# A change to a kernel

A Trainium2 kernel in raw Bass. Each change is traced through the code before it is run; then its result is given, and at the end why.

## The inputs

From the reference program:

~~~python
D_MODEL = 1024
BATCH = 1
SEQ = 256
DEPTH = 2
HEAD_DIM = 64
FOX_HEADS = 4
SB_HEADS = 4
MLA_HEADS = 4
MLA_Q_RANK = 256
MLA_KV_RANK = 128
MLA_NOPE_DIM = 64
MLA_ROPE_DIM = 32
MLA_V_DIM = 128
ROPE_THETA = 10000.0
BLOCK_Q = 128
FOX_W = FOX_HEADS * HEAD_DIM
SB_W = SB_HEADS * HEAD_DIM
MLA_W = MLA_HEADS * MLA_V_DIM
MIX_W = FOX_W + SB_W + MLA_W
IN_SPLITS = (FOX_W, FOX_W, FOX_W, FOX_HEADS, SB_W, SB_W, SB_W, MLA_Q_RANK, MLA_KV_RANK, MLA_ROPE_DIM)
IN_W = sum(IN_SPLITS)
PEER_HEADS = 8
PEER_NKEYS = 128
PEER_EXPERTS = PEER_NKEYS * PEER_NKEYS
PEER_QDIM = 128
PEER_TOPK = 16
TOKEN_CHUNK = 128
PLE_DIM = 256
EPS = 1e-6
kernel_name = "hymba_fox_stickbreak_mla_peer_trunk"
_drawn_inputs = setup_inputs
def setup_inputs(seed: int = 0) -> dict:
    key = jax.random.key(seed)
    ks = jax.random.split(key, 24)
    f32 = jnp.float32
    def normal(k, shape, scale):
        return jax.random.normal(k, shape, f32) * scale
    def gain(k, shape):
        return 1.0 + 0.02 * jax.random.normal(k, shape, f32)
    return {
        "x": normal(ks[0], (BATCH, SEQ, D_MODEL), 1.0),
        "p": normal(ks[1], (DEPTH, BATCH, SEQ, PLE_DIM), 1.0),
        "positions": jnp.broadcast_to(jnp.arange(SEQ, dtype=jnp.int32), (BATCH, SEQ)),
        "norm_mix_g": gain(ks[2], (DEPTH, D_MODEL)),
        "w_in": normal(ks[3], (DEPTH, D_MODEL, IN_W), D_MODEL ** -0.5),
        "b_forget": jax.random.uniform(ks[4], (DEPTH, FOX_HEADS), f32, 1.0, 5.0),
        "mla_q_norm_g": gain(ks[5], (DEPTH, MLA_Q_RANK)),
        "w_uq": normal(ks[6], (DEPTH, MLA_Q_RANK, MLA_HEADS * (MLA_NOPE_DIM + MLA_ROPE_DIM)), MLA_Q_RANK ** -0.5),
        "mla_kv_norm_g": gain(ks[7], (DEPTH, MLA_KV_RANK)),
        "w_ukv": normal(ks[8], (DEPTH, MLA_KV_RANK, MLA_HEADS * (MLA_NOPE_DIM + MLA_V_DIM)), MLA_KV_RANK ** -0.5),
        "mix_out_norm_g": gain(ks[9], (DEPTH, MIX_W)),
        "w_o": normal(ks[10], (DEPTH, MIX_W, D_MODEL), MIX_W ** -0.5),
        "norm_ffn_g": gain(ks[11], (DEPTH, D_MODEL)),
        "peer_w_query": normal(ks[12], (DEPTH, D_MODEL, PEER_HEADS * PEER_QDIM), D_MODEL ** -0.5),
        "peer_sub_keys": normal(ks[13], (DEPTH, PEER_HEADS, 2, PEER_NKEYS, PEER_QDIM // 2), (PEER_QDIM // 2) ** -0.5),
        "peer_u": normal(ks[14], (DEPTH, PEER_EXPERTS, D_MODEL), D_MODEL ** -0.5),
        "peer_v": normal(ks[15], (DEPTH, PEER_EXPERTS, D_MODEL), PEER_HEADS ** -0.5),
        "w_ple": normal(ks[16], (DEPTH, PLE_DIM, D_MODEL), PLE_DIM ** -0.5),
        "ple_norm_g": gain(ks[17], (DEPTH, D_MODEL)),
        "w_ple_gate": normal(ks[18], (DEPTH, D_MODEL, D_MODEL), D_MODEL ** -0.5),
        "final_norm_g": gain(ks[19], (D_MODEL,)),
    }
def setup_inputs(seed=0):
    import zlib
    import numpy as np
    out = dict(_drawn_inputs(seed))
    spreads = {}
    factors = {'mla_q_norm_g': 2.987, 'ple_norm_g': 24.427, 'final_norm_g': 8.086}
    for name, (base, spread) in spreads.items():
        noise = np.random.default_rng([zlib.crc32(name.encode()), seed]).standard_normal(out[name].shape)
        drawn = base * np.exp(spread * noise) if base else spread * noise
        out[name] = __import__('jax').numpy.asarray(drawn.astype(out[name].dtype))
    for name, factor in factors.items():
        out[name] = (out[name] * factor).astype(out[name].dtype)
    return out
~~~

## The kernel

This version passes the check below. Parts that the changes do not touch are left out, as marked.

~~~python
from contextlib import ExitStack
import numpy as np
import concourse.bass as bass
from concourse import mybir
ALU = mybir.AluOpType
ACT = mybir.ActivationFunctionType
AX_X = mybir.AxisListType.X
F32 = mybir.dt.float32
I32 = mybir.dt.int32
U32 = mybir.dt.uint32
P = 128
D = 1024
KT = D // P
SEQ, TILES, DEPTH = 256, 2, 2
STEPS = DEPTH * TILES
HEADS, HD = 4, 64
NOPE, ROPE, VD = 64, 32, 128
QK = NOPE + ROPE
QR, KVR = 256, 128
FOX_SCALE, MLA_SCALE = HD ** -0.5, QK ** -0.5
IN_W = 3 * 256 + 4 + 3 * 256 + QR + KVR + ROPE
EPS = 1e-6
PH, NKEY, TOPK = 8, 128, 16
EXPERTS = NKEY * NKEY
PAIRS = PH * TOPK
RING = 8
WRING, WSLOT = 3, 2048
HELD = KT // 2 + 1
KEPT = WRING
OUT_HELD = KT // 2 - 1
NEG = -1e30
HALF = ROPE // 2
C_ID, C_LE, C_GT, C_STRICT, C_LATER, C_BLOCK, C_FREQ, C_IOTA, C_ONE = 0, 128, 256, 384, 512, 640, 704, 720, 736
C_W = 737
HALF_P, HALF_D = P // 2, D // 2
TILES_PE = [(0, 0), (1, 1), (1, 0), (0, 1)]
COPIES = len(TILES_PE)
G_MIX, G_Q, G_KV, G_OUT, G_PLE, G_W = 0, 8, 10, 11, 19, 27
IN_LOADS = [("in", k) for k in range(KT)]
REST_LOADS = [("out", k) for k in range(OUT_HELD)]
EMBED_LOADS = [("gate", k) for k in range(KT // 2)]
CHUNKS, CHUNK_HEADS = 4, PH // 4
CHUNK_PAIRS = CHUNK_HEADS * TOPK
def layer_tile(s):
    return s // TILES, s % TILES
def weight_order():
    order = [(kind, k, 0) for kind, k in REST_LOADS] + [("ple", 0, 0)]
    for w in range(STEPS):
        if w >= 1:
            order += [(kind, k, w - 1) for kind, k in EMBED_LOADS
                      if w < STEPS - 1 or k < KEPT]
        if w + 1 < STEPS:
            order += [(kind, k, w + 1) for kind, k in (IN_LOADS if w >= 1 else []) + REST_LOADS]
    return order
SLAB = 2.4
FRONT = [5] + [SLAB] * KT
LEAVE = [2, 2, 3]
HOPS = [2, 2, 2, 3, 3, 4, 4, 4, 3, 2.5, 2, 2, 1.5, 1.5]
REST = HOPS + [SLAB] * (KT // 2) + [5] + [SLAB] * (KT // 2) + [3]
CHOOSE = [2.3] * 6
EMBED = [3] + [SLAB] * 4
def window_turns(w):
    turns = CHOOSE * (CHUNKS - 1) if w == 0 else EMBED
    if w + 1 < STEPS:
        return turns + (FRONT + LEAVE if w >= 1 else []) + REST + CHOOSE * CHUNKS + [2]
    return turns + [2, 2, 96]
def gate_heads(s, c):
    if s == 0:
        return slice(c * CHUNK_HEADS, (c + 1) * CHUNK_HEADS)
    return slice(0, PH) if c == CHUNKS - 1 else None
class Shares:
    def __init__(self, stream, step):
        self.stream, self.step, self.turns, self.n, self.sent = stream, step, window_turns(step), 0, 0
    def __call__(self):
        self.n += 1
        assert self.n <= len(self.turns)
        a, b = self.sent, round(PAIRS * sum(self.turns[:self.n]) / sum(self.turns))
        if self.n < len(self.turns):
            b = max(a, b - self.stream.behind)
        self.sent = b
        self.stream(self.step, a, b)
class Stream:
    def __init__(self, body, behind=0):
        self.body, self.behind = body, behind
    def __call__(self, step, a, b):
        for k in range(a, b):
            self.body(step, k)
def walk(stream, parts):
    def nothing():
        pass
    ahead = parts["ahead"]
    parts["front"](0, ahead)
    parts["leave"](0, ahead)
    parts["rest"](0, ahead)
    parts["choose"](0, 0, ahead)
    parts["leave"](1, nothing)
    for w in range(STEPS):
        parts["begin"](w)
        turn = Shares(stream, w)
        if w == 0:
            for c in range(1, CHUNKS):
                parts["choose"](0, c, turn)
        if w >= 1:
            parts["lift"](w - 1)
            parts["embed"](w - 1, turn)
        if w + 1 < STEPS:
            if w >= 1:
                parts["front"](w + 1, turn)
                parts["leave"](w + 1, turn)
            parts["rest"](w + 1, turn)
            for c in range(CHUNKS):
                parts["choose"](w + 1, c, turn)
        else:
            turn()
            parts["finish"](0)
            turn()
            parts["lift"](w)
        assert turn.n == len(turn.turns) - 1
        turn()
    parts["begin"](STEPS)
    parts["embed"](STEPS - 1, nothing)
    parts["finish"](1)
def trunk(nc, x, p_t, pos, gains, forget_b, ffn_g, final_g, w_in, w_latent, w_out, w_query, keys,
          rows, w_ple, w_gate, consts, out):
    with ExitStack() as ctx:
        def sb(name, shape, dt=F32):
            return ctx.enter_context(nc.sbuf_tensor(name, shape, dt))
        def sem(name):
            return ctx.enter_context(nc.semaphore(name))
        ring = sb("ring", [P, RING, 2 * D])
        wring = sb("wring", [P, WRING, WSLOT])
        h = sb("h", [P, TILES, D])
        hT = sb("hT", [P, KT, P])
        y = sb("y", [P, D])
        xc = sb("xc", [P, 2, D])
        wa = sb("wa", [P, 2048])
        wb = sb("wb", [P, 2048])
        cst = sb("cst", [P, C_W])
        gn = sb("gn", [P, DEPTH, G_W])
        fb = sb("fb", [P, DEPTH, HEADS])
        row_gain = sb("row_gain", [P, D])
        held = sb("held", [P, HELD, WSLOT])
        held_latent = sb("held_latent", [P, 6 * 256])
        held_keys = sb("held_keys", [P, PH * NKEY])
        lifts = sb("lifts", [P, TILES, D])
# ... lines 146 to 160 left out
        FT = sb("FT", [P, SEQ])
        peak = sb("peak", [P, 2, HEADS])
        den = sb("den", [P, 2, HEADS])
        ffn_r = sb("ffn_r", [P, 2])
        ssq = sb("ssq", [P, 3])
        inv = sb("inv", [P, 4, 3])
# ... lines 167 to 170 left out
        gate = sb("gate", [P, 2, PAIRS])
        ids = sb("ids", [P, 2, PAIRS], I32)
        table_spare = sb("table_spare", [P, 1])
        pre = sb("pre", [P, RING])
        gel = sb("gel", [P, RING])
        act_w = sb("act_w", [P, RING])
        diag = sb("diag", [P, RING, HALF_P])
        acc = ctx.enter_context(nc.psum_tensor("acc", [P, 2, 512], F32))
        bank = [ctx.enter_context(nc.psum_tensor(f"bank{i}", [P, 512], F32)) for i in range(6)]
        ident = cst[:, C_ID:C_ID + P]
# ... lines 181 to 186 left out
        block_id = cst[:, C_BLOCK:C_BLOCK + HALF_P]
# ... lines 188 to 206 left out
        best_i = part_i[:, 1]
        pT = (lifts[:, 1, 0:2 * SEQ].rearrange("p (a s) -> p a s", a=2), kTf[:])
        hT_next = xc[:, 1, :].rearrange("p (k c) -> p k c", k=KT)
        queryT = y[:, :].rearrange("p (h c) -> p h c", h=PH)
        def rows_of(r):
            return slice(r * HALF_P, (r + 1) * HALF_P)
        def cols_of(c):
            return slice(c * HALF_D, (c + 1) * HALF_D)
        def score(hp):
            hd, half = divmod(hp, 2)
            return bank[4 * half + hd // 4][:, hd % 4 * P:hd % 4 * P + P]
# ... lines 218 to 223 left out
        row_gain_in = sem("row_gain_in")
        held_in = [sem(f"held_in{i}") for i in range(HELD)]
        lift_read = sem("lift_read")
# ... lines 227 to 236 left out
        row_used = sem("row_used")
# ... lines 238 to 240 left out
        dve_done = sem("dve_done")
        act_done = sem("act_done")
# ... lines 243 to 247 left out
        hT_ready = sem("hT_ready")
# ... lines 249 to 288 left out
        gate_half = sem("gate_half")
        sig_ready = sem("sig_ready")
        result_ready = sem("result_ready")
        stored = sem("stored")
        def leave_banks(s):
            return (bank[2], bank[3]) if s == 1 else (bank[0], bank[1])
        def out_banks(s):
            b = ((1, 3), (4, 0), (5, 2)) if s == 0 else ((2, 3), (4, 5), (0, 1))
            return [([bank[i] for i in pair], slab) for pair, slab in zip(b, (0, 1, 3))]
        order = weight_order()
        block = ctx.enter_context(nc.Block())
        def wait_products(eng, kind, s, last=KT):
            eng.wait_ge(weight_used, 1 + max(n for n, (a, k, b) in enumerate(order) if (a, b) == (kind, s) and k <= last))
        def front_banks(s):
            return [acc[:, 0, :], acc[:, 1, :], acc[:, 0, :], acc[:, 1, :]] if s == 1 else [b[:, :] for b in bank[2:6]]
        def waiter(eng):
            seen = {}
            def next_of(s, n=1):
                seen[s.name] = seen.get(s.name, 0) + n
                eng.wait_ge(s, seen[s.name])
            return next_of
        @block.sync
        def _(sp):
            def load(dst, src, s):
                sp.dma_start(dst, src).then_inc(s, 16)
            load(h[:, 0, :], x[0:P, :], x_in[0])
            load(cst[:], consts, consts_in)
# ... lines 316 to 331 left out
            def slab(i):
                return held[:, i, :].rearrange("p (a n) -> p a n", a=2)
            def load_p(l):
                load(pT[l], p_t[l * 2 * P:(l + 1) * 2 * P, :].rearrange("(a p) s -> p a s", p=P), pT_in[l])
            for n, (kind, k, s) in enumerate(order):
# ... lines 337 to 358 left out
                if (kind, k, s) == ("gate", 2, STEPS - 2):
                    sp.wait_ge(query_ready, 2 * STEPS)
                    load_p(1)
                    load(slab(0), source["ple"](l, 0), held_in[0])
# ... lines 363 to 366 left out
                else:
                    dst = wring[:, n % WRING, 0:src.shape[1]]
                sp.dma_start(dst, src).then_inc(weight_in[n % WRING], 16)
                if n == WRING - 1:
                    load(row_gain[:], ffn_g[0].partition_broadcast(P), row_gain_in)
            sp.wait_ge(ids_ready, CHUNKS * STEPS)
            load(row_gain[:], final_g.partition_broadcast(P), row_gain_in)
            for t in range(TILES):
                for c in range(2):
                    sp.wait_ge(result_ready, 2 * t + c + 1)
                    cols = slice(c * 512, (c + 1) * 512)
                    sp.dma_start(out[t * P:(t + 1) * P, cols], (y, wa[:, D:])[t][:, cols]).then_inc(stored, 16)
            sp.wait_ge(stored, 16 * 2 * TILES)
        @block.gpsimd
        def _(pool):
            for n in range(STEPS * PAIRS):
                w, k = divmod(n, PAIRS)
                if k % CHUNK_PAIRS == 0:
                    pool.wait_ge(ids_ready, n // CHUNK_PAIRS + 1)
                if n < RING:
                    pool.wait_ge(slab_used, n + 1)
                else:
                    pool.wait_ge(row_used, n - RING + 1)
                pool.indirect_dma_start(
                    out=ring[:, n % RING, :], out_offset=None, in_=rows,
                    in_offset=bass.IndirectOffsetOnAxis(ap=ids[:, w % 2, k:k + 1], axis=0),
                ).then_inc(row_in[n % RING], 16)
        @block.tensor
        def _(pe):
            next_of = waiter(pe)
            used = [0]
            def weights(ahead_by=0):
                n = used[0] + ahead_by
                pe.wait_ge(weight_in[n % WRING], 16 * (n // WRING + 1))
                return wring[:, n % WRING, :]
            def release(last):
                used[0] += 1
                last.then_inc(weight_used, 1)
            def experts(step, k):
                n = step * PAIRS + k
                j = n % RING
                pe.wait_ge(diag_ready, n + 1)
                for r, c in TILES_PE:
                    last = pe.matmul(acc[rows_of(c), r, :], diag[rows_of(r), j, :], ring[rows_of(r), j, D:][:, cols_of(c)],
                                     start=False, stop=True, skip_group_check=True)
                last.then_inc(row_used, 1)
            def begin(w):
                if w == STEPS:
                    return
                if w >= 1:
                    pe.wait_ge(acc_read, COPIES * w)
                else:
                    next_of(heads_ready, 2)
                for r, c in TILES_PE:
                    pe.matmul(acc[rows_of(c), r, :], block_id[rows_of(r), :], h[rows_of(r), w % 2, cols_of(c)],
                              start=True, stop=True, skip_group_check=True)
            def turn_half(src, half):
                for k in range(half * KT // 2, (half + 1) * KT // 2):
                    last = pe.transpose(bank[half][:, k % 4 * P:k % 4 * P + P], src[:, k * P:(k + 1) * P], ident)
                last.then_inc(turned, 1)
            def turn_rows(src):
                for half in range(2):
                    turn_half(src, half)
# ... lines 430 to 456 left out
            def turn_probs(s, src):
                l, t = layer_tile(s)
                next_of(probs_ready, HEADS)
                for kt in range(t + 1):
                    for hd in range(HEADS):
                        last = pe.transpose(bank[2 + kt][:, hd * P:(hd + 1) * P], src[:, hd, kt * P:(kt + 1) * P], ident)
                last.then_inc(probs_turned, 1)
            def weigh(s, dst, src, v, width):
                l, t = layer_tile(s)
                for hd in range(HEADS):
                    for kt in range(t + 1):
                        last = pe.matmul(dst[:, hd * width:(hd + 1) * width], src[:, kt, hd * P:(hd + 1) * P],
                                         v(kt, hd), start=(kt == 0), stop=(kt == t))
                last.then_inc(attended, 1)
# ... lines 471 to 528 left out
            def turn_group(g):
                next_of(group_in)
                for k in (2 * g, 2 * g + 1):
                    last = pe.transpose(bank[5][:, k * P:(k + 1) * P], y[:, k * P:(k + 1) * P], ident)
                last.then_inc(group_turned, 1)
# ... lines 534 to 666 left out
            def products(l, t, w, b):
                for c in range(2):
                    for k in range(2):
                        last = pe.matmul(b[c][:, :], pT[l][:, k, t * P:(t + 1) * P],
                                         w[:, k * D + c * 512:k * D + c * 512 + 512], start=(k == 0), stop=(k == 1))
                return last
            def choose(s, c, turn):
                if (s, c) == (0, 1):
                    next_of(latT_ready)
                    next_of(cum_copied)
                    pe.wait_ge(pT_in[0], 16)
                    products(0, 0, weights(), bank[2:4]).then_inc(lift_made, 1)
                elif (s, c) == (0, 3):
                    next_of(lift_copied, 2)
                    release(products(0, 1, weights(), bank[2:4]))
                for _ in CHOOSE:
                    turn()
            def lift(s):
                l, t = layer_tile(s)
                if l == 0:
                    return
                if s == STEPS - 2:
                    next_of(held_in[0], 16)
                    pe.wait_ge(pT_in[1], 16)
                if s == STEPS - 1:
                    pe.wait_ge(lift_read, 2)
                products(l, t, held[:, 0, :], bank[4:6])
            def embed(s, turn):
                l, t = layer_tile(s)
                for half in range(2):
                    pe.wait_ge(acc_read, COPIES * s + COPIES // 2 * (half + 1))
                    turn_half(h[:, t, :], half)
                turn()
                def gate(c, k, w):
                    for a in range(2):
                        last = pe.matmul(bank[2 + c][:, :], hT[:, 2 * k + a, :],
                                         w[:, a * D + c * 512:a * D + c * 512 + 512],
                                         start=(k == 0 and a == 0), stop=(k == KT // 2 - 1 and a == 1))
                    return last
                if s < STEPS - 1:
                    for k in range(KT // 2):
                        if k % (KT // 4) == 0:
                            next_of(hT_ready)
                        kept = l == DEPTH - 1 and k >= KEPT
                        if kept:
                            next_of(held_in[1], 16)
                        w = held[:, 1, :] if kept else weights()
                        last = gate(0, k, w)
                        if k == KT // 2 - 1:
                            last.then_inc(gate_half, 1)
                        last = gate(1, k, w)
                        if kept:
                            last.then_inc(gate_half, 1)
                        else:
                            release(last)
                        turn()
                    return
                for c in range(2):
                    for k in range(KT // 2):
                        if c == 0 and k % (KT // 4) == 0:
                            next_of(hT_ready)
                        w = wring[:, (len(order) - KEPT + k) % WRING, :] if k < KEPT else held[:, 1, :]
                        last = gate(c, k, w)
                    last.then_inc(gate_half, 1)
            walk(Stream(experts, 2), {"front": front, "leave": leave, "rest": rest, "choose": choose, "embed": embed, "lift": lift,
                                       "begin": begin, "finish": lambda t: None, "ahead": ahead})
        @block.scalar
        def _(act):
            next_of = waiter(act)
            def experts(step, k):
                n = step * PAIRS + k
                j = n % RING
                act.wait_ge(dotted, n + 1)
                act.activation(gel[:, j:j + 1], pre[:, j:j + 1], ACT.Gelu).then_inc(gelued, 1)
                act.wait_ge(gelued, n + 1)
                act.activation(act_w[:, j:j + 1], gate[:, step % 2, k:k + 1], ACT.Copy,
                               scale=gel[:, j:j + 1]).then_inc(weighted, 1)
                act.wait_ge(weighted, n + 1)
                act.activation(diag[:, j, :], block_id, ACT.Copy, scale=act_w[:, j:j + 1]).then_inc(diag_ready, 1)
            class GatedStream(Stream):
                def __call__(self, step, a, b):
                    if b > a:
                        act.wait_ge(gate_ready, CHUNKS + step if step else -(-b // CHUNK_PAIRS))
                    Stream.__call__(self, step, a, b)
            def exps(s, src, slot, scale):
                l, t = layer_tile(s)
                next_of(peak_ready)
                for hd in range(HEADS):
                    act.activation(src[:, hd, 0:(t + 1) * P], src[:, hd, 0:(t + 1) * P], ACT.Exp,
                                   bias=peak[:, slot, hd:hd + 1], scale=scale,
                                   accum_out=den[:, slot, hd:hd + 1]).then_inc(probs_ready, 1)
            def copy_probsT(s):
                l, t = layer_tile(s)
                next_of(probs_turned)
                for kt in range(t + 1):
                    act.activation(probsT[:, kt, :], bank[2 + kt][:, :], ACT.Copy).then_inc(probsT_ready, 1)
            def copy_heads(s):
                l, t = layer_tile(s)
# ... lines 765 to 774 left out
            def ahead():
                n = ahead_turn[0]
                ahead_turn[0] += 1
                if n == 1:
                    act.wait_ge(angles_ready, 2)
                    act.activation(sin[:], ang[:], ACT.Sin).then_inc(trig_ready, 1)
                    act.activation(cos[:], turns_n[:], ACT.Sin).then_inc(trig_ready, 1)
                if n == 22:
                    next_of(ahead_heads)
                    copy_heads(1)
            def front(s, turn):
                for _ in FRONT:
                    turn()
# ... lines 788 to 859 left out
            def choose(s, c, turn):
# ... lines 861 to 869 left out
                if (s, c) in ((0, 1), (0, 3)):
# ... lines 871 to 874 left out
                    for half in range(2):
                        act.activation(lifts[:, c // 2, half * 512:(half + 1) * 512], bank[2 + half][:, :],
                                       ACT.Copy).then_inc(lift_copied, 1)
            def begin(w):
                if w == 0:
                    act.activation(table_spare[:], ident[:, 0:1], ACT.Gelu).then_inc(act_done, 1)
                    next_of(act_done)
            def embed(s, turn):
                for _ in EMBED:
                    turn()
                act.activation(table_spare[:], ident[:, 0:1], ACT.Sigmoid).then_inc(act_done, 1)
                next_of(act_done)
                next_of(ple_r)
                for c in range(2):
                    if c == 0 or s >= STEPS - 2:
                        next_of(gate_half)
                    else:
                        wait_products(act, "gate", s)
                    act.activation(gate_s[:, c * 512:(c + 1) * 512], bank[2 + c][:, :], ACT.Sigmoid,
                                   scale=inv[:, 1, 0:1]).then_inc(sig_ready, 1)
            walk(GatedStream(experts, 1), {"front": front, "leave": leave, "rest": rest, "choose": choose, "embed": embed, "lift": lambda s: None,
                          "begin": begin, "finish": lambda t: None, "ahead": ahead})
        @block.vector
        def _(dve):
            next_of = waiter(dve)
            def link(ins):
                ins.then_inc(dve_done, 1)
                next_of(dve_done)
            def experts(step, k):
                n = step * PAIRS + k
                j = n % RING
                dve.wait_ge(row_in[j], (n // RING + 1) * 16)
                u = ring[:, j, 0:D]
                dve.tensor_tensor_reduce(out=u, in0=u, in1=xc[:, step % 2, :], scale=1.0, scalar=0.0,
                                         op0=ALU.mult, op1=ALU.add, accum_out=pre[:, j:j + 1]).then_inc(dotted, 1)
            def rsqrt(sizes, done=dve_done):
                n = len(sizes)
                v, g, a, b = (inv[:, i, 0:n] for i in range(4))
                for i, size in enumerate(sizes):
                    link(dve.tensor_scalar(inv[:, 0, i:i + 1], ssq[:, i:i + 1], 1.0 / size, EPS, ALU.mult, ALU.add))
                link(dve.tensor_scalar(g.bitcast(U32), v.bitcast(U32), 1, None, ALU.logical_shift_right))
                link(dve.tensor_scalar(g.bitcast(I32), g.bitcast(I32), -1.0, float(0x5f3759df), ALU.mult, ALU.add))
                for i in range(3):
                    link(dve.tensor_tensor(a, g, v, ALU.mult))
                    link(dve.scalar_tensor_tensor(out=b, in0=a, scalar=-0.5, in1=g, op0=ALU.mult, op1=ALU.mult))
                    last = dve.scalar_tensor_tensor(out=g, in0=b, scalar=1.5, in1=g, op0=ALU.add, op1=ALU.mult)
                    s = done if i == 2 else dve_done
                    last.then_inc(s, 1)
                    next_of(s)
            def squares(src, i, junk):
                link(dve.tensor_tensor_reduce(out=junk, in0=src, in1=src, scale=1.0, scalar=0.0,
                                              op0=ALU.mult, op1=ALU.add, accum_out=ssq[:, i:i + 1]))
            def norm_rows(src):
                squares(src, 0, y[:, :])
                rsqrt([D])
                dve.tensor_scalar(y[:, :], src, inv[:, 1, 0:1], None, ALU.mult).then_inc(normed, 1)
            def copy_hT(gain, hT=hT):
                for c in range(2):
                    next_of(turned)
                    src = bank[c][:, :].rearrange("p (k c) -> p k c", k=4)
                    if gain is None:
                        ins = dve.tensor_copy(hT[:, 4 * c:4 * c + 4, :], src)
                    else:
                        g = gain[:, 4 * c:4 * c + 4].unsqueeze(2).broadcast_to([P, 4, P])
                        ins = dve.tensor_tensor(hT[:, 4 * c:4 * c + 4, :], src, g, ALU.mult)
                    ins.then_inc(hT_ready, 1)
# ... lines 941 to 957 left out
            def copy_group(g, l):
                k = 2 * g
                next_of(group_turned)
                gain = gn[:, l, G_OUT + k:G_OUT + k + 2].unsqueeze(2).broadcast_to([P, 2, P])
                dve.tensor_tensor(hT[:, k:k + 2, :], bank[5][:, k * P:(k + 2) * P].rearrange("p (k c) -> p k c", k=2),
                                  gain, ALU.mult).then_inc(group_hT, 1)
            def normalised(dst, src, slot, width):
                next_of(probs_ready, HEADS)
                link(dve.reciprocal(den[:, slot, :], den[:, slot, :]))
                dve.tensor_tensor(dst, src.rearrange("p (h c) -> p h c", h=HEADS),
                                  den[:, slot, :].unsqueeze(2).broadcast_to([P, HEADS, width]),
                                  ALU.mult).then_inc(group_in, 1)
# ... lines 970 to 1005 left out
            def ahead():
                n = ahead_turn[0]
                ahead_turn[0] += 1
                if n == 1:
                    dve.wait_ge(small_in, 32)
                    angles()
                    dve.wait_ge(x_in[1], 16)
                    norm_rows(h[:, 1, :])
                if n == 4:
                    copy_hT(gn[:, 0, G_MIX:G_MIX + KT], hT_next)
# ... lines 1016 to 1224 left out
            def begin(w):
                if w == 0:
                    return
                dve.wait_ge(row_used, w * PAIRS)
                for c in range(2):
                    for r in range(2):
                        dve.tensor_copy(h[rows_of(r), (w - 1) % 2, cols_of(c)], acc[rows_of(c), r, :]).then_inc(acc_read, 1)
                dve.wait_ge(acc_read, COPIES * w)
            def embed(s, turn):
                l, t = layer_tile(s)
                turn()
                copy_hT(gn[:, l, G_PLE:G_PLE + KT])
                squares(h[:, t, :], 0, wa[:, 0:D])
                rsqrt([D], ple_r)
                for _ in EMBED[1:]:
                    turn()
                for c in range(2):
                    next_of(sig_ready)
                    g = gate_s[:, c * 512:(c + 1) * 512]
                    part = h[:, t, c * 512:(c + 1) * 512]
                    if l == 0:
                        if c == 0:
                            next_of(lift_copied, 2)
                        made = lifts[:, t, c * 512:(c + 1) * 512]
                    else:
                        made = bank[4 + c][:, :]
                    link(dve.tensor_tensor(g, g, made, ALU.mult))
                    ins = dve.tensor_tensor(part, part, g, ALU.add)
                    if s == STEPS - 2:
                        ins.then_inc(lift_read, 1)
                        next_of(lift_read)
                    else:
                        link(ins)
                    if l == DEPTH - 1:
                        squares(part, 1 + c, wa[:, c * 512:(c + 1) * 512])
            def finish(t):
                link(dve.tensor_tensor(ssq[:, 0:1], ssq[:, 1:2], ssq[:, 2:3], ALU.add))
                rsqrt([D])
                if t == 0:
                    next_of(row_gain_in, 16)
                for c in range(2):
                    cols = slice(c * 512, (c + 1) * 512)
                    dve.scalar_tensor_tensor(out=(y, wa[:, D:])[t][:, cols], in0=h[:, t, cols], scalar=inv[:, 1, 0:1],
                                             in1=row_gain[:, cols], op0=ALU.mult, op1=ALU.mult).then_inc(result_ready, 1)
            walk(Stream(experts), {"front": front, "leave": leave, "rest": rest, "choose": choose, "embed": embed, "lift": lambda s: None,
                                        "begin": begin, "finish": finish, "ahead": ahead})
def constants():
    c = np.zeros((P, C_W), np.float32)
    i = np.arange(P)
    c[:, C_ID:C_ID + P] = np.eye(P)
    c[:, C_LE:C_LE + P] = i[:, None] <= i[None, :]
    c[:, C_GT:C_GT + P] = i[:, None] > i[None, :]
    c[:, C_ONE] = 1.0
    c[:, C_STRICT:C_STRICT + P] = i[:, None] < i[None, :]
    c[:, C_LATER:C_LATER + P] = np.where(i[:, None] < i[None, :], 0.0, NEG)
    c[:, C_FREQ:C_FREQ + HALF] = np.float32(10000.0) ** (-np.arange(HALF, dtype=np.float32) / np.float32(HALF))
    c[:, C_IOTA:C_IOTA + TOPK] = np.arange(TOPK)
    c[:, C_BLOCK:C_BLOCK + HALF_P] = np.tile(np.eye(HALF_P), (2, 1))
    return c
def kernel(x, p, positions, norm_mix_g, w_in, b_forget, mla_q_norm_g, w_uq, mla_kv_norm_g, w_ukv,
# ... lines 1285 to 1288 left out
    def slabs(g):
        g = np.asarray(g)
        return g.reshape(DEPTH, -1, P)
    gains = np.concatenate([slabs(norm_mix_g), slabs(mla_q_norm_g), slabs(mla_kv_norm_g),
                            slabs(mix_out_norm_g), slabs(ple_norm_g)], axis=1)
# ... lines 1294 to 1314 left out
    for name, a in arrays.items():
        a = np.ascontiguousarray(a)
        feed["in_" + name] = a
        aps[name] = nc.dram_tensor("in_" + name, a.shape, mybir.dt.from_np(a.dtype), kind="ExternalInput").ap()
    out = nc.dram_tensor("out", (SEQ, D), F32, kind="ExternalOutput").ap()
# ... lines 1320 to 1323 left out
~~~

## The check

Each version is built for the chip and then run in the instruction-level simulator with its race detector on. The run must end, and the outputs must be finite and agree with the reference within bounds. A version can fail by a data race, a semaphore race, a deadlock, NaN or inf, wrong values, a read of memory that it has not written, or a refusal by the build. The simulator fills memory that was never written with NaN and refuses most reads of bytes that still belong to an earlier tile.

## Change 1, to the kernel above

~~~diff
--- before.py
+++ after.py
@@ -29,6 +29,8 @@
 KEPT = WRING
 OUT_HELD = KT // 2 - 1
 NEG = -1e30
+TAIL = 8
+WHOLE = PAIRS - 2 * TAIL
 HALF = ROPE // 2
 C_ID, C_LE, C_GT, C_STRICT, C_LATER, C_BLOCK, C_FREQ, C_IOTA, C_ONE = 0, 128, 256, 384, 512, 640, 704, 720, 736
 C_W = 737
@@ -74,7 +76,8 @@
     def __call__(self):
         self.n += 1
         assert self.n <= len(self.turns)
-        a, b = self.sent, round(PAIRS * sum(self.turns[:self.n]) / sum(self.turns))
+        total = PAIRS - TAIL if self.step == STEPS - 1 else PAIRS
+        a, b = self.sent, round(total * sum(self.turns[:self.n]) / sum(self.turns))
         if self.n < len(self.turns):
             b = max(a, b - self.stream.behind)
         self.sent = b
@@ -117,9 +120,7 @@
             parts["lift"](w)
         assert turn.n == len(turn.turns) - 1
         turn()
-    parts["begin"](STEPS)
-    parts["embed"](STEPS - 1, nothing)
-    parts["finish"](1)
+    parts["tail"](lambda i: stream(STEPS - 1, PAIRS - TAIL + i, PAIRS - TAIL + i + 1))
 def trunk(nc, x, p_t, pos, gains, forget_b, ffn_g, final_g, w_in, w_latent, w_out, w_query, keys,
           rows, w_ple, w_gate, consts, out):
     with ExitStack() as ctx:
@@ -207,6 +208,13 @@
         best_i = part_i[:, 1]
         pT = (lifts[:, 1, 0:2 * SEQ].rearrange("p (a s) -> p a s", a=2), kTf[:])
         hT_next = xc[:, 1, :].rearrange("p (k c) -> p k c", k=KT)
+        xc_tail = (xc[:, 0, :], lifts[:, 0, :])
+        gain_tail = lifts[:, 1, 0:512]
+        h_tail = wa[:, 0:1024].rearrange("p (r n) -> p r n", r=2)
+        result_tail = wa[:, 1024:2048].rearrange("p (r n) -> p r n", r=2)
+        sig_tail = wb[:, 0:1024].rearrange("p (r n) -> p r n", r=2)
+        ids_tail = ids[:, 0, 0:2 * TAIL]
+        gate_tail = gate[:, 0, 0:2 * TAIL]
         queryT = y[:, :].rearrange("p (h c) -> p h c", h=PH)
         def rows_of(r):
             return slice(r * HALF_P, (r + 1) * HALF_P)
@@ -289,6 +297,20 @@
         gate_half = sem("gate_half")
         sig_ready = sem("sig_ready")
         result_ready = sem("result_ready")
+        ids_tail_ready = sem("ids_tail_ready")
+        gate_tail_ready = sem("gate_tail_ready")
+        xc_tail_ready = sem("xc_tail_ready")
+        gain_tail_in = sem("gain_tail_in")
+        tail_copied = sem("tail_copied")
+        tail_turned = sem("tail_turned")
+        tail_hT = sem("tail_hT")
+        tail_squares = sem("tail_squares")
+        tail_total = sem("tail_total")
+        tail_r = sem("tail_r")
+        tail_gated = sem("tail_gated")
+        tail_sig = sem("tail_sig")
+        tail_scaled = sem("tail_scaled")
+        tail_result = sem("tail_result")
         stored = sem("stored")
         def leave_banks(s):
             return (bank[2], bank[3]) if s == 1 else (bank[0], bank[1])
@@ -371,12 +393,15 @@
                     load(row_gain[:], ffn_g[0].partition_broadcast(P), row_gain_in)
             sp.wait_ge(ids_ready, CHUNKS * STEPS)
             load(row_gain[:], final_g.partition_broadcast(P), row_gain_in)
-            for t in range(TILES):
-                for c in range(2):
-                    sp.wait_ge(result_ready, 2 * t + c + 1)
-                    cols = slice(c * 512, (c + 1) * 512)
-                    sp.dma_start(out[t * P:(t + 1) * P, cols], (y, wa[:, D:])[t][:, cols]).then_inc(stored, 16)
-            sp.wait_ge(stored, 16 * 2 * TILES)
+            for c in range(2):
+                load(gain_tail[rows_of(c), :], final_g[cols_of(c)].partition_broadcast(HALF_P), gain_tail_in)
+            for c in range(2):
+                sp.wait_ge(result_ready, c + 1)
+                sp.dma_start(out[0:P, cols_of(c)], y[:, cols_of(c)]).then_inc(stored, 16)
+            sp.wait_ge(tail_result, 1)
+            for c in range(2):
+                sp.dma_start(out[P + HALF_P:2 * P, cols_of(c)], result_tail[rows_of(c), 1, :]).then_inc(stored, 16)
+            sp.wait_ge(stored, 16 * 2 * 3)
         @block.gpsimd
         def _(pool):
             for n in range(STEPS * PAIRS):
@@ -387,9 +412,13 @@
                     pool.wait_ge(slab_used, n + 1)
                 else:
                     pool.wait_ge(row_used, n - RING + 1)
+                index = ids[:, w % 2, k:k + 1]
+                if w == STEPS - 1 and k >= WHOLE:
+                    pool.wait_ge(ids_tail_ready, 4)
+                    index = ids_tail[:, k - WHOLE:k - WHOLE + 1]
                 pool.indirect_dma_start(
                     out=ring[:, n % RING, :], out_offset=None, in_=rows,
-                    in_offset=bass.IndirectOffsetOnAxis(ap=ids[:, w % 2, k:k + 1], axis=0),
+                    in_offset=bass.IndirectOffsetOnAxis(ap=index, axis=0),
                 ).then_inc(row_in[n % RING], 16)
         @block.tensor
         def _(pe):
@@ -406,13 +435,18 @@
                 n = step * PAIRS + k
                 j = n % RING
                 pe.wait_ge(diag_ready, n + 1)
+                if step == STEPS - 1 and k >= WHOLE:
+                    r = (k - WHOLE) // TAIL
+                    for c in range(2):
+                        last = pe.matmul(acc[rows_of(c), r, :], diag[:, j, :], ring[:, j, D:][:, cols_of(c)],
+                                         start=False, stop=True, skip_group_check=True)
+                    last.then_inc(row_used, 1)
+                    return
                 for r, c in TILES_PE:
                     last = pe.matmul(acc[rows_of(c), r, :], diag[rows_of(r), j, :], ring[rows_of(r), j, D:][:, cols_of(c)],
                                      start=False, stop=True, skip_group_check=True)
                 last.then_inc(row_used, 1)
             def begin(w):
-                if w == STEPS:
-                    return
                 if w >= 1:
                     pe.wait_ge(acc_read, COPIES * w)
                 else:
@@ -688,9 +722,17 @@
                 if s == STEPS - 2:
                     next_of(held_in[0], 16)
                     pe.wait_ge(pT_in[1], 16)
-                if s == STEPS - 1:
-                    pe.wait_ge(lift_read, 2)
-                products(l, t, held[:, 0, :], bank[4:6])
+                if s < STEPS - 1:
+                    products(l, t, held[:, 0, :], bank[4:6])
+                    return
+                pe.wait_ge(lift_read, 2)
+                for r in range(2):
+                    tokens = slice(t * P + r * HALF_P, t * P + (r + 1) * HALF_P)
+                    for k in range(2):
+                        for c in range(2):
+                            pe.matmul(bank[4 + r][rows_of(c), :], pT[l][:, k, tokens],
+                                      held[:, 0, :][:, k * D + c * 512:k * D + c * 512 + 512],
+                                      start=(k == 0), stop=(k == 1), skip_group_check=True)
             def embed(s, turn):
                 l, t = layer_tile(s)
                 for half in range(2):
@@ -703,33 +745,63 @@
                                          w[:, a * D + c * 512:a * D + c * 512 + 512],
                                          start=(k == 0 and a == 0), stop=(k == KT // 2 - 1 and a == 1))
                     return last
-                if s < STEPS - 1:
-                    for k in range(KT // 2):
-                        if k % (KT // 4) == 0:
-                            next_of(hT_ready)
-                        kept = l == DEPTH - 1 and k >= KEPT
-                        if kept:
-                            next_of(held_in[1], 16)
-                        w = held[:, 1, :] if kept else weights()
-                        last = gate(0, k, w)
-                        if k == KT // 2 - 1:
-                            last.then_inc(gate_half, 1)
-                        last = gate(1, k, w)
-                        if kept:
-                            last.then_inc(gate_half, 1)
-                        else:
-                            release(last)
-                        turn()
-                    return
-                for c in range(2):
-                    for k in range(KT // 2):
-                        if c == 0 and k % (KT // 4) == 0:
-                            next_of(hT_ready)
-                        w = wring[:, (len(order) - KEPT + k) % WRING, :] if k < KEPT else held[:, 1, :]
-                        last = gate(c, k, w)
-                    last.then_inc(gate_half, 1)
+                for k in range(KT // 2):
+                    if k % (KT // 4) == 0:
+                        next_of(hT_ready)
+                    kept = l == DEPTH - 1 and k >= KEPT
+                    if kept:
+                        next_of(held_in[1], 16)
+                    w = held[:, 1, :] if kept else weights()
+                    last = gate(0, k, w)
+                    if k == KT // 2 - 1:
+                        last.then_inc(gate_half, 1)
+                    last = gate(1, k, w)
+                    if kept:
+                        last.then_inc(gate_half, 1)
+                    else:
+                        release(last)
+                    turn()
+            def tail(row):
+                def turn_tail(r):
+                    for j in range(KT // 2):
+                        pe.wait_ge(tail_copied, 2 * r + 1 + j // 2)
+                        last = pe.transpose(bank[r][:, j * P:(j + 1) * P], h_tail[:, r, j * P:(j + 1) * P], ident)
+                        if j % 2:
+                            last.then_inc(tail_turned, 1)
+                def totals(dst, n, count):
+                    pe.wait_ge(tail_squares, count)
+                    for c in range(2):
+                        last = pe.matmul(dst[rows_of(c), :], block_id, ssq[:, 0:n], start=True, stop=True,
+                                         skip_group_check=True)
+                    last.then_inc(tail_total, 1)
+                def gates(r, first, end):
+                    for i in range(first, end):
+                        c_k, j = divmod((0, 4, 1, 5, 2, 6, 3, 7)[i], KT // 2)
+                        pe.wait_ge(tail_hT, 2 * r + 1 + j // 2)
+                        slab, a = divmod(c_k * (KT // 2) + j, 2)
+                        w = wring[:, (len(order) - KEPT + slab) % WRING, :] if slab < KEPT else held[:, 1, :]
+                        for c in range(2):
+                            last = pe.matmul(bank[2 + r][rows_of(c), :],
+                                             hT[:, 4 * r + j, c_k * HALF_P:(c_k + 1) * HALF_P],
+                                             w[:, a * D + c * 512:a * D + c * 512 + 512],
+                                             start=(i == 0), stop=(i == KT - 1), skip_group_check=True)
+                    if end == KT:
+                        last.then_inc(tail_gated, 1)
+                row(0)
+                row(1)
+                turn_tail(0)
+                row(2)
+                totals(bank[1][:, 0:1], 1, 1)
+                row(3)
+                for i in range(4):
+                    gates(0, 2 * i, 2 * i + 2)
+                    row(4 + i)
+                turn_tail(1)
+                totals(bank[0][:, 0:1], 1, 2)
+                gates(1, 0, KT)
+                totals(bank[0][:, 2:4], 2, 4)
             walk(Stream(experts, 2), {"front": front, "leave": leave, "rest": rest, "choose": choose, "embed": embed, "lift": lift,
-                                       "begin": begin, "finish": lambda t: None, "ahead": ahead})
+                                       "begin": begin, "finish": lambda t: None, "ahead": ahead, "tail": tail})
         @block.scalar
         def _(act):
             next_of = waiter(act)
@@ -739,7 +811,11 @@
                 act.wait_ge(dotted, n + 1)
                 act.activation(gel[:, j:j + 1], pre[:, j:j + 1], ACT.Gelu).then_inc(gelued, 1)
                 act.wait_ge(gelued, n + 1)
-                act.activation(act_w[:, j:j + 1], gate[:, step % 2, k:k + 1], ACT.Copy,
+                g = gate[:, step % 2, k:k + 1]
+                if step == STEPS - 1 and k >= WHOLE:
+                    act.wait_ge(gate_tail_ready, 4)
+                    g = gate_tail[:, k - WHOLE:k - WHOLE + 1]
+                act.activation(act_w[:, j:j + 1], g, ACT.Copy,
                                scale=gel[:, j:j + 1]).then_inc(weighted, 1)
                 act.wait_ge(weighted, n + 1)
                 act.activation(diag[:, j, :], block_id, ACT.Copy, scale=act_w[:, j:j + 1]).then_inc(diag_ready, 1)
@@ -892,8 +968,27 @@
                         wait_products(act, "gate", s)
                     act.activation(gate_s[:, c * 512:(c + 1) * 512], bank[2 + c][:, :], ACT.Sigmoid,
                                    scale=inv[:, 1, 0:1]).then_inc(sig_ready, 1)
-            walk(GatedStream(experts, 1), {"front": front, "leave": leave, "rest": rest, "choose": choose, "embed": embed, "lift": lambda s: None,
-                          "begin": begin, "finish": lambda t: None, "ahead": ahead})
+            def lift(s):
+                if s == STEPS - 1:
+                    for r in range(2):
+                        act.activation(xc_tail[1][rows_of(r), :], xc[rows_of(1), 1, :], ACT.Copy).then_inc(xc_tail_ready, 1)
+            def tail(row):
+                for i in range(TAIL):
+                    row(i)
+                act.activation(table_spare[:], ident[:, 0:1], ACT.Sigmoid).then_inc(act_done, 1)
+                next_of(act_done)
+                for r in range(2):
+                    act.wait_ge(tail_r, r + 1)
+                    act.wait_ge(tail_gated, r + 1)
+                    act.activation(sig_tail[:, r, :], bank[2 + r][:, :], ACT.Sigmoid,
+                                   scale=ffn_r[:, r:r + 1]).then_inc(tail_sig, 1)
+                act.wait_ge(tail_scaled, 1)
+                act.activation(result_tail[:, 0, :], sig_tail[:, 0, :], ACT.Copy, scale=inv[:, 1, 0:1]).then_inc(act_done, 1)
+                next_of(act_done)
+                for c in range(2):
+                    act.dma_start(out[P:P + HALF_P, cols_of(c)], result_tail[rows_of(c), 0, :]).then_inc(stored, 16)
+            walk(GatedStream(experts, 1), {"front": front, "leave": leave, "rest": rest, "choose": choose, "embed": embed, "lift": lift,
+                          "begin": begin, "finish": lambda t: None, "ahead": ahead, "tail": tail})
         @block.vector
         def _(dve):
             next_of = waiter(dve)
@@ -905,9 +1000,14 @@
                 j = n % RING
                 dve.wait_ge(row_in[j], (n // RING + 1) * 16)
                 u = ring[:, j, 0:D]
-                dve.tensor_tensor_reduce(out=u, in0=u, in1=xc[:, step % 2, :], scale=1.0, scalar=0.0,
+                x = xc[:, step % 2, :]
+                if step == STEPS - 1 and k >= WHOLE:
+                    r = (k - WHOLE) // TAIL
+                    dve.wait_ge(xc_tail_ready, 4)
+                    x = xc_tail[r]
+                dve.tensor_tensor_reduce(out=u, in0=u, in1=x, scale=1.0, scalar=0.0,
                                          op0=ALU.mult, op1=ALU.add, accum_out=pre[:, j:j + 1]).then_inc(dotted, 1)
-            def rsqrt(sizes, done=dve_done):
+            def rsqrt(sizes, done=dve_done, ssq=ssq):
                 n = len(sizes)
                 v, g, a, b = (inv[:, i, 0:n] for i in range(4))
                 for i, size in enumerate(sizes):
@@ -1257,17 +1357,78 @@
                         link(ins)
                     if l == DEPTH - 1:
                         squares(part, 1 + c, wa[:, c * 512:(c + 1) * 512])
+            def lift(s):
+                if s < STEPS - 1:
+                    return
+                for r in range(2):
+                    for i in range(2):
+                        dve.tensor_copy(ids_tail[rows_of(i), r * TAIL:(r + 1) * TAIL],
+                                        ids[rows_of(r), 1, WHOLE + i:PAIRS:2]).then_inc(ids_tail_ready, 1)
+                        dve.tensor_copy(gate_tail[rows_of(i), r * TAIL:(r + 1) * TAIL],
+                                        gate[rows_of(r), 1, WHOLE + i:PAIRS:2]).then_inc(gate_tail_ready, 1)
+                for i in range(2):
+                    dve.tensor_copy(xc_tail[0][rows_of(i), :], xc[rows_of(0), 1, :]).then_inc(xc_tail_ready, 1)
+            def tail(row):
+                def copy(r):
+                    dve.wait_ge(row_used, STEPS * PAIRS - TAIL * (1 - r))
+                    for half in range(2):
+                        cols = slice(half * 256, (half + 1) * 256)
+                        dve.tensor_copy(h_tail[:, r, cols], acc[:, r, cols]).then_inc(tail_copied, 1)
+                    dve.wait_ge(tail_copied, 2 * r + 2)
+                    tail_square(r, 0)
+                def tail_square(r, i):
+                    dve.tensor_tensor_reduce(out=wb[:, 1024:1536], in0=h_tail[:, r, :], in1=h_tail[:, r, :], scale=1.0,
+                                             scalar=0.0, op0=ALU.mult, op1=ALU.add,
+                                             accum_out=ssq[:, i:i + 1]).then_inc(tail_squares, 1)
+                    next_of(tail_squares)
+                def gains(r):
+                    gain = gn[:, 1, G_PLE:G_PLE + KT].rearrange("p (c j) -> p j c", c=2)
+                    for half in range(2):
+                        next_of(tail_turned)
+                        js = slice(2 * half, 2 * half + 2)
+                        src = bank[r][:, half * 256:(half + 1) * 256].rearrange("p (j c n) -> p j c n", j=2, c=2)
+                        dst = hT[:, 4 * r + 2 * half:4 * r + 2 * half + 2, :].rearrange("p j (c n) -> p j c n", c=2)
+                        dve.tensor_tensor(dst, src, gain[:, js, :].unsqueeze(3).broadcast_to([P, 2, 2, HALF_P]),
+                                          ALU.mult).then_inc(tail_hT, 1)
+                def keep_r(r):
+                    next_of(tail_total)
+                    rsqrt([D], ssq=bank[1 - r])
+                    dve.tensor_copy(ffn_r[:, r:r + 1], inv[:, 1, 0:1]).then_inc(tail_r, 1)
+                def add(r):
+                    next_of(tail_sig)
+                    link(dve.tensor_tensor(sig_tail[:, r, :], sig_tail[:, r, :], bank[4 + r][:, :], ALU.mult))
+                    link(dve.tensor_tensor(h_tail[:, r, :], h_tail[:, r, :], sig_tail[:, r, :], ALU.add))
+                    tail_square(r, r)
+                row(0)
+                row(1)
+                copy(0)
+                row(2)
+                gains(0)
+                row(3)
+                keep_r(0)
+                for i in range(4, TAIL):
+                    row(i)
+                copy(1)
+                gains(1)
+                keep_r(1)
+                add(0)
+                dve.wait_ge(gain_tail_in, 32)
+                link(dve.tensor_tensor(sig_tail[:, 0, :], h_tail[:, 0, :], gain_tail, ALU.mult))
+                add(1)
+                next_of(tail_total)
+                rsqrt([D, D], done=tail_scaled, ssq=bank[0][:, 2:4])
+                dve.scalar_tensor_tensor(out=result_tail[:, 1, :], in0=h_tail[:, 1, :], scalar=inv[:, 1, 1:2],
+                                         in1=gain_tail, op0=ALU.mult, op1=ALU.mult).then_inc(tail_result, 1)
             def finish(t):
                 link(dve.tensor_tensor(ssq[:, 0:1], ssq[:, 1:2], ssq[:, 2:3], ALU.add))
                 rsqrt([D])
-                if t == 0:
-                    next_of(row_gain_in, 16)
+                next_of(row_gain_in, 16)
                 for c in range(2):
                     cols = slice(c * 512, (c + 1) * 512)
-                    dve.scalar_tensor_tensor(out=(y, wa[:, D:])[t][:, cols], in0=h[:, t, cols], scalar=inv[:, 1, 0:1],
+                    dve.scalar_tensor_tensor(out=y[:, cols], in0=h[:, t, cols], scalar=inv[:, 1, 0:1],
                                              in1=row_gain[:, cols], op0=ALU.mult, op1=ALU.mult).then_inc(result_ready, 1)
-            walk(Stream(experts), {"front": front, "leave": leave, "rest": rest, "choose": choose, "embed": embed, "lift": lambda s: None,
-                                        "begin": begin, "finish": finish, "ahead": ahead})
+            walk(Stream(experts), {"front": front, "leave": leave, "rest": rest, "choose": choose, "embed": embed, "lift": lift,
+                                        "begin": begin, "finish": finish, "ahead": ahead, "tail": tail})
 def constants():
     c = np.zeros((P, C_W), np.float32)
     i = np.arange(P)
~~~

### Trace

1. The diff, in its order.
 - Constants: `TAIL = 8`, `WHOLE = 112`.
 - `Shares`: the last step totals 120. `walk` replaces begin, embed and finish for the last step by `tail`.
 - Aliases: `xc[:,0]`, `lifts`, `wa`, `wb`, `ids[:,0,0:16]`, `gate[:,0,0:16]`; 14 semaphores.
 - SP: loads `gain_tail`, stores y and `result_tail` half 1. Pool: new index for k >= 112.
 - PE: K=128 experts, `lift` into banks 4 and 5 in quarters, shorter `embed`, new `tail` on banks 0 to 3.
 - ACT: new gate operand, `lift`, `tail`, two stores.
 - DVE: new dot operand, `rsqrt(ssq=)`, `lift`, `tail`, shorter `finish`.

2. Turns of window 3. `window_turns(3)` has 5 + 3 = 8 entries, summing to 112.6. `embed(2)` takes 5, the two calls around `finish(0)` make 7, and the assertion wants 7. After call 7, b = round(120*16.6/112.6) = 18; the eighth gives 120. Row 112 therefore follows `lift(3)` on every engine, and the tail sends 120 to 127.

3. Do the aliases overwrite live data? `begin(3)` on DVE waits `row_used` >= 384, so every gather, gate read and dot of step 2 is over before `ids[:,0]`, `gate[:,0]` and `xc[:,0]` change. `lifts[:,0]` was last read in `embed(0)`. `gain_tail` loads after `ids_ready` 16, signalled by DVE after `embed(1)` read `lifts[:,1]`. ACT's source `xc[:,1]` is covered by the `dotted` waits of earlier step 3 rows. These overwrites are ordered.

4. Are the 16 pairs correct? For r=0, partitions 0:64 take pairs 112,114,...,126 and partitions 64:128 take 113,...,127, both for tokens 0:64. Two values of r give 16 gathers. `diag[:, j, :]` is [128,64] with each weight at p%64, so K=128 sums both halves' experts into `acc[rows_of(c), r, :]`. `begin(3)` set the written bits there. Each new ready semaphore gets four increments before its wait of 4: ids and gate from DVE, xc from two engines. The arithmetic agrees with the old sum.

5. Can the tail deadlock? DVE does rows 120 and 121, then `copy(0)` waits 3*128+128-8 = 504, reached when PE finishes row 119. PE rows 120 and 121 precede `turn_tail(0)`, which needs `tail_copied` 1 and 2. Row 122 on PE needs the dot that DVE makes after `copy(0)`. `gains(0)` needs `tail_turned` 1 and 2, made before PE row 122; `keep_r(0)` needs `tail_total` 1, made before row 123. Rows 124 to 127 alternate with the gates, and `copy(1)` waits 512. ACT issues all eight rows before its sigmoid. No cycle appears.

6. Accumulation and layout. The transposed block j holds h for k = 4c+j in columns c*64+m. The gain view `p (c j) -> p j c` matches. `gates` decodes 0,4,1,5,2,6,3,7 into the same k, and `slab, a = divmod(k, 2)` selects its weights. Starts are at i=0 for each 64-partition half, in different quadrants, so neither clears the other. `block_id` sums the two column halves' squares onto both halves.

7. Is one total overwritten early? `turn_tail(1)` covers `bank[1][:,0:1]`, but waits `tail_copied` 3, which DVE issues after `keep_r(0)`. `bank[0][:,0:1]` follows `tail_squares` 2, after `gains(0)`. `bank[0][:,2:4]` follows count 4, after `keep_r(1)`. The ssq rewrites come after the matching `tail_total` wait. All three close.

8. Stores: y gives two, `result_tail` half 1 two, ACT two; 6*16 = 96 equals `16 * 2 * 3`. ACT waits `act_done` before its stores, and SP waits `tail_result`. New DVE operands have at most one PSUM input.

9. Who orders DVE's first gain read against PE's later transposes? PE runs `pe.transpose(bank[r][:, j * P:(j + 1) * P], ...)` for j = 0..3, with `if j % 2: last.then_inc(tail_turned, 1)`. The first increment for r=0 comes at j=1, and j=2 and j=3 still write columns 256:512 of bank 0. DVE runs `next_of(tail_turned)` with value 1, then reads `bank[0][:, 0:256]`. Both touch the same bank and every quadrant. The columns are disjoint, which does not help: the Trainium skill's PSUM page says TensorE writes and VectorE reads of one bank and quadrant collide even at disjoint columns, and asks for guarding by bank.

10. Could another wait close it? PE's j=2 and j=3 wait only `tail_copied` 2, already given by `copy(0)` before the read. DVE's other waits are `row_used` 504, its own `tail_copied` 2 and `tail_squares` 1, `xc_tail_ready` 4 and the gather of row 122, which needs only `row_used` 499. None depends on PE's j=3. For r=1, j=2 waits `tail_copied` 4, and DVE waits `tail_squares` 2 and `tail_turned` 3; again nothing covers j=3. DVE's square after the copies usually gives PE time, but that is a duration, not an edge. The printed transposes of `turn_half` instead put each half in its own bank with one increment per bank.

11. The switch at row 112 goes from 64-row tiles to full 128-row matmuls into acc. The Trainium skill warns of different row tiles writing one bank. A full-height matmul occupies both row groups, and matmuls complete in program order, so this is the weaker concern. Left-out `front`, `rest`, `choose` and `top16` lines decide nothing found here.

12. Weighing: values, counts, aliases and progress hold. The one open place is bank 0 (and bank 1 for r=1), where a half-bank semaphore releases a DVE read while PE transposes into the other half are unordered with it. A detector that works on ordering would report it as a PSUM bank conflict; one that only sees actual overlap might let it by. The forecast is a data race, with considerable uncertainty.

Verdict before the run: it fails with a data race (chance of passing: 48 in 100).

### Result

The version failed with a data race.

~~~text
PsumBankConflict: PSUM bank conflict (core 0): DVE READ(bank0) and the earlier PE WRITE(bank0) both use PSUM bank 2, partitions 0-31, and nothing orders them: the earlier instruction is PE instruction #3232 and engine DVE is only synchronized with PE instructions through #3230.
Prior Instruction I-6203 :  PE Matmult wait:S[tail_copied]>=2 out=[dt.float32@bank0_set+384:[[512, 128], [1, 128]]] in=[dt.float32@cst_set:[[737, 128], [1, 128]], dt.float32@wa_set+384:[[2048, 128], [1, 128]]] start_tensor_calc=True stop_tensor_calc=True is_transpose=True tile_size=(128, 128) tile_position=(0, 0)  update:S[tail_turned]++1
Current Instruction I-13062 : DVE TensorTensor wait:S[tail_turned]>=1 out=[dt.float32@hT_set:[[1024, 128], [1, 256]]] in=[dt.float32@bank0_set:[[512, 128], [1, 256]], dt.float32@gn_set+46:[[54, 128], [1, 2], [4, 2], [0, 64]]] op=AluOpType.mult  update:S[tail_hT]++1
~~~

## Trying a fix

Step 9 found it: PE #3232 is `turn_tail(0)`'s j=3 transpose at `bank0_set+384`; the DVE TensorTensor is `gains(0)`'s first half, synchronized only through #3230, j=1. `gains` must wait for both increments of its bank, for either r; moving the PE increment would change more counts.

~~~diff
--- before.py
+++ after.py
@@ -1385,5 +1385,5 @@
                     gain = gn[:, 1, G_PLE:G_PLE + KT].rearrange("p (c j) -> p j c", c=2)
                     for half in range(2):
-                        next_of(tail_turned)
+                        dve.wait_ge(tail_turned, 2 * r + 2)
                         js = slice(2 * half, 2 * half + 2)
                         src = bank[r][:, half * 256:(half + 1) * 256].rearrange("p (j c n) -> p j c n", j=2, c=2)
~~~

The waits become 2 and 4, which only the j=3 transposes complete, so all PE writes to the bank precede either read. Those transposes need only `tail_copied` 2 or 4, given before `gains`, so no cycle arises. Increment 3 follows `tail_copied` 3, after the wait for 2, so no semaphore race comes with it. The totals, gates and copies use other banks or wait by count. A later fault hidden behind this one, in values or a left-out line, is the remaining risk. Chance of passing: 84 in 100.

The patched version passed the check.

The run confirms that waiting for 2 and 4 satisfies the check, for both values of r; the patched version was not run on a chip. The patch cures the fault. It gives up DVE's gain multiply of the first half running beside the later two transposes of its bank. Giving each half its own bank, as `turn_half` does, would be another place to mend and could keep a signal per half, but banks 0 and 1 also take the totals, whose writes would then need ordering too. That version was not run.

## Why change 1 failed

The deciding rule, from the message and the Trainium skill's PSUM page, is that a TensorE write and a VectorE read of one bank and quadrant must be ordered, whatever the columns. Before the change, `turn_half` raised `turned` once, after all four transposes of its bank, and `copy_hT` read after that. By that page an overlap on a chip raises `PSUM_COLLISION` and can return wrong data. Whether the timing overlaps there was not run.

The trace in hindsight. The trace's forecast was right. Steps 9 and 10 decided it, and they hold. The count of 499 for the gather of row 122 recomputes (506 - 8 + 1).

In step 2 the 18 is DVE's share; ACT stops at 17 and PE at 16, and row 112 still follows `lift(3)`. In step 3 the signaller of `ids_ready` and the writer of `xc[:, 1, :]` for step 3 stand in left-out lines.

The result settles the doubt in step 12: the checker objects to missing order. The pair for r=1 was not reported by the failing run; the patched version orders it too, by its wait for 4. The full-height matmuls of step 11 remain there and pass the simulator, which settles nothing about the chip.

To carry over. When a change splits one PSUM bank's production into parts with a semaphore increment per part, check whether TensorE still writes that bank, in a quadrant that the reader touches, after the increment that releases a VectorE or ScalarE access. Disjoint columns do not separate the two; different quadrants or different banks do.
